# A change to a kernel

A Trainium2 kernel in raw Bass. Each change is traced through the code before it is run; then its result is given, and at the end why.

## The inputs

From the reference program:

~~~python
D_MODEL = 1024
BATCH = 1
SEQ = 512
DEPTH = 1
POOL_WIDTH = D_MODEL // 2
POOL_WINDOWS = (2, 4, 8, 16)
N_POOL_GROUPS = len(POOL_WINDOWS)
POOL_GROUP = POOL_WIDTH // N_POOL_GROUPS
N_HEADS = 8
HEAD_DIM = 64
ATTN_WIDTH = N_HEADS * HEAD_DIM
MOBA_BLOCK = 256
MOBA_TOPK = 3
Q_CHUNK = 32
D_FF = 4 * D_MODEL
N_BRANCHES = 2
IN_WIDTH = POOL_WIDTH + 3 * ATTN_WIDTH + N_BRANCHES * D_MODEL
EPS = 1e-6
NEG = -1e30
DEPTH_2 = 2
N_MIXERS = 2
N_DIFF_LAYERS = (DEPTH_2 + 1) // 2
N_SWA_LAYERS = DEPTH_2 // 2
DIFF_HEADS = 8
DIFF_HEAD_DIM = D_MODEL // DIFF_HEADS // 2
DIFF_Q_BLOCK = 128
SWA_Q_HEADS = 16
SWA_KV_HEADS = 4
SWA_GROUP = SWA_Q_HEADS // SWA_KV_HEADS
SWA_HEAD_DIM = D_MODEL // SWA_Q_HEADS
WINDOW = 128
SWA_BLOCK = WINDOW
ROPE_DIM = 64
ROPE_THETA = 10000.0
D_FF_2 = 2816
CONV_WIDTH = 3
PLE_DIM = 256
_drawn_inputs = setup_inputs
def setup_inputs(seed=0):
    out = dict(first_inputs(seed))
    for name, value in second_inputs(seed + 1).items():
        if name != "x":
            out[name + "_2"] = value
    return out
def setup_inputs(seed=0):
    import zlib
    import numpy as np
    out = dict(_drawn_inputs(seed))
    spreads = {}
    factors = {'norm_mix_pre': 3.202,
     'b_gate': 25.634,
     'pool_scale': 11.615,
     'norm_mix_post': 11.205,
     'norm_mlp_pre': 17.527,
     'norm_mlp_post': 13.638,
     'ple_norm_2': 52.101,
     'diff_lambda_2': 5.525,
     'diff_subln_2': 9.155,
     'swa_sinks_2': 29.904,
     'ffn_conv_b_2': 14.106,
     'attn_norm_2': 2.691,
     'ffn_norm_2': 5.331}
    for name, (base, spread) in spreads.items():
        noise = np.random.default_rng([zlib.crc32(name.encode()), seed]).standard_normal(out[name].shape)
        drawn = base * np.exp(spread * noise) if base else spread * noise
        out[name] = __import__('jax').numpy.asarray(drawn.astype(out[name].dtype))
    for name, factor in factors.items():
        out[name] = (out[name] * factor).astype(out[name].dtype)
    return out
~~~

## The kernel

This version passes the check below. Parts that the changes do not touch are left out, as marked.

~~~python
from contextlib import ExitStack
import numpy as np
import concourse.bass as bass
from concourse import mybir
F = mybir.dt.float32
R = mybir.dt.float32r
I32 = mybir.dt.int32
ACT = mybir.ActivationFunctionType
ALU = mybir.AluOpType
AX = mybir.AxisListType.X
S = 512
NC = 8
EPS = 1e-6
# ... lines 14 to 33 left out
    def mark(self, key, by=1):
        self.n += by
        self.at[key] = self.n
        return self.sem, by
# ... lines 38 to 40 left out
    def wait_ge(self, signal, key):
        value = 0 if isinstance(self.e, Count) else signal.at[key]
        if self.seen.get(signal.name, 0) < value:
            self.seen[signal.name] = value
            self.e.wait_ge(signal.sem, value)
class Count:
    def wait_ge(self, *a, **k):
        return self
    then_inc = dma_start = matmul = transpose = activation = tensor_tensor = tensor_scalar = wait_ge
    scalar_tensor_tensor = tensor_tensor_reduce = tensor_copy = stream_shuffle = reciprocal = wait_ge
    reduce_max = reduce_sum = memset = affine_select = wait_ge
class Pool:
    def __init__(self, views):
        self.views, self.free = dict(enumerate(views)), [(i, ()) for i in range(len(views))]
    def get(self):
        assert self.free, "no buffer is free"
        i, events = self.free.pop(0)
        return i, self.views[i], tuple(events)
# ... lines 59 to 67 left out
        self.free = [x for x in self.free if x[0] < first]
        assert len(gone) == len(self.views) - first
        for i, _ in gone:
            del self.views[i]
        return tuple(t for _, ts in gone for t in ts)
# ... lines 73 to 89 left out
class Machine:
    def __init__(self, nc, ctx):
        def sb(name, shape, dt):
            return ctx.enter_context(nc.sbuf_tensor(name, shape, dt))
# ... lines 94 to 105 left out
        self.sm = sb("sm", [128, 96], F)
# ... lines 107 to 110 left out
        self.banks = [ctx.enter_context(nc.psum_tensor(f"b{i}", [128, S], F)) for i in range(8)]
        self.lam = self.sm[:, 92:93]
# ... lines 113 to 115 left out
    def sig(self, name):
        return self.signals.setdefault(name, Signal(name))
    def hl(self, i):
        return self.ra[:, i, 0, :], self.ra[:, i, 1, :]
    def vc(self, name, i):
        return self.vec[:, V_COLS[name] + i:V_COLS[name] + i + 1]
STB = 7
# ... lines 123 to 131 left out
def sync_program(e, m, table):
    w = Lane(e)
    for n, (kind, a) in enumerate(table):
# ... lines 135 to 139 left out
        elif kind == "weights":
            slot, src, split_of_slot, landed = a
            if split_of_slot is not None:
                w.wait_ge(*split_of_slot)
            e.dma_start(m.raw[:, slot, :, :].rearrange("p a b -> p (a b)"), src).then_inc(*landed.mark(n, 16))
        elif kind == "store":
            dst, src, scaled, stored = a
            w.wait_ge(*scaled)
# ... lines 148 to 150 left out
def gpsimd_program(e, m, table):
    w = Lane(e)
    w_high, w_low, low, els = (m.sig(k) for k in ("w_high", "w_low_p", "low_p", "elem_p"))
    for n, (kind, a) in enumerate(table):
        if kind == "constants":
            e.memset(m.ident[:, :], 0.0).then_inc(*els.mark((n, 0)))
            e.memset(m.ones[:, :], 1.0).then_inc(*els.mark((n, 1)))
            w.wait_ge(els, (n, 0))
            e.affine_select(out=m.ident[:, :], in_=m.ident[:, :], compare_op=ALU.not_equal, fill=1.0, base=0,
                            pattern=[[-1, 128]], channel_multiplier=1).then_inc(*els.mark(n))
        elif kind == "split":
            src, (wh, wl), landed, unit_used = a
            w.wait_ge(*landed)
# ... lines 164 to 174 stand in the diff
            w.wait_ge(*sum_ready)
            e.tensor_tensor(m.ssq[:, :], m.ssq[:, :], q, ALU.add).then_inc(*els.mark(n))
        elif kind == "rope" and a[6] == "p":
            sh, t1, sr = a[0], a[1], a[5]
            w.wait_ge(m.sig("rope_v"), (n, 0))
            w.wait_ge(*a[9])
            e.tensor_tensor(sh, sh, sr, ALU.mult).then_inc(*els.mark((n, 0)))
            w.wait_ge(m.sig("rope_v"), (n, 1))
            w.wait_ge(els, (n, 0))
            e.tensor_tensor(t1, t1, sh, ALU.add).then_inc(*els.mark(n))
        elif kind == "silu":
            z, y, conv = a
            w.wait_ge(m.sig("act"), n)
            e.tensor_tensor(y, y, z, ALU.mult).then_inc(*els.mark(n))
def scalar_program(e, m, table):
    w = Lane(e)
    w_high, high, square, act, soft = (m.sig(k) for k in ("w_high", "high", "square", "act", "soft_a"))
    for n, (kind, a) in enumerate(table):
        if kind == "split":
            src, (wh, wl), landed, unit_used = a
            w.wait_ge(*landed)
            if unit_used is not None:
# ... lines 197 to 206 stand in the diff
        elif kind == "input_high":
            uh, src, g, made, free = a
            for t in made + free:
                w.wait_ge(*t)
            e.activation(uh, src, ACT.Copy, scale=g).then_inc(*high.mark(n))
        elif kind == "square_first":
            src, made, sum_free = a
# ... lines 214 to 216 left out
        elif kind == "square_add":
            q, free, src, _, made, sum_ready = a
# ... lines 219 to 221 left out
        elif kind == "copy_rb":
            spread_done, free = a
            w.wait_ge(*spread_done)
            for t in free:
                w.wait_ge(*t)
            e.activation(m.rb[:, :], m.banks[STB][:, :], ACT.Copy).then_inc(*act.mark(n))
        elif kind == "sine":
            dst, r, reduced, which = a
# ... lines 230 to 242 stand in the diff
            e.activation(p, p, ACT.Exp, bias=nm, scale=sl, accum_out=su).then_inc(*soft.mark((n, 0)))
            if es is not None:
                e.activation(es, sink, ACT.Exp, bias=nm).then_inc(*soft.mark((n, 1)))
        elif kind == "turn_high":
            dst, src, turned, free = a
            w.wait_ge(*turned)
            for t in free:
                w.wait_ge(*t)
            e.activation(dst, src, ACT.Copy).then_inc(*high.mark(n))
        elif kind == "out_high":
            oh, src, pv_done = a
            w.wait_ge(*pv_done)
            e.activation(oh, src, ACT.Copy).then_inc(*high.mark(n))
        elif kind == "gate":
            z, b, rb, bias, free, mm_done = a
            w.wait_ge(m.sig("evac"), n)
            e.activation(z, z, ACT.Sigmoid, bias=bias).then_inc(*act.mark(n))
        elif kind == "copy_out":
# ... lines 261 to 264 left out
            e.activation(dst, m.banks[b][:, :], ACT.Copy).then_inc(*act.mark(n))
        elif kind == "relu2":
            z, b, rb, free, mm_done = a
            w.wait_ge(m.sig("evac"), n)
            e.activation(z, z, ACT.Square).then_inc(*act.mark(n))
        elif kind == "lambda":
            z, landed = a
            w.wait_ge(m.sig("stat_v"), (n, 1))
            e.activation(z[:, 386:388], z[:, 384:386], ACT.Exp).then_inc(*act.mark(n))
# ... lines 274 to 279 left out
        elif kind == "conv_one":
# ... lines 281 to 284 left out
            e.activation(y, z, ACT.Identity, scale=mid, bias=cb).then_inc(*act.mark(n))
# ... lines 286 to 289 left out
        elif kind == "ple":
            j, b, z, y, rb, copied, free, h_done, mm_done = a
            w.wait_ge(m.sig("evac"), (n, 0))
            e.activation(z, z, ACT.Sigmoid).then_inc(*act.mark(n))
def tensor_program(e, m, table):
    w = Lane(e)
    mm, score, turned, pv, stat = (m.sig(k) for k in ("mm", "score", "turned", "pv", "stat_t"))
    for n, (kind, a) in enumerate(table):
# ... lines 298 to 332 left out
        elif kind == "pv":
# ... lines 334 to 336 left out
            first = True
            for k, (_, kt, lo, hi) in enumerate(parts):
# ... lines 339 to 344 left out
                first = False
# ... lines 346 to 354 left out
        elif kind == "spread":
            col, rooted, free = a
# ... lines 357 to 359 left out
            for q in range(4):
                x = e.matmul(m.banks[STB][:, 128 * q:128 * q + 128],
                             m.sm[:, col + q:col + q + 1].to_broadcast([128, 128]), m.ident[:, :],
                             start=True, stop=True)
            x.then_inc(*stat.mark(n))
        elif kind == "pool_mm":
# ... lines 366 to 368 left out
            ps = m.banks[b][:, :]
            e.matmul(ps, pwh[:, cs], gh, start=True, stop=False)
            e.matmul(ps, pwh[:, cs], gl, start=False, stop=False)
            e.matmul(ps, pwl[:, cs], gh, start=False, stop=True).then_inc(*mm.mark((n, 0)))
def vector_program(e, m, table):
    w = Lane(e)
    evac, low, soft, els, stat, rope = (m.sig(k) for k in ("evac", "low_v", "soft_v", "elem_v", "stat_v", "rope_v"))
    banks = m.banks
    for n, (kind, a) in enumerate(table):
        if kind == "hold" and a[0] == "dve":
# ... lines 379 to 389 stand in the diff
            for t in made + free:
                w.wait_ge(*t)
            e.scalar_tensor_tensor(out=ul, in0=src, scalar=g, in1=uh.bitcast(F), op0=ALU.mult,
                                   op1=ALU.subtract).then_inc(*low.mark(n))
        elif kind == "square_add" and a[3] == "v":
            q, free, src, _, made, sum_ready = a
            w.wait_ge(m.sig("square"), n)
# ... lines 397 to 408 stand in the diff
            e.tensor_scalar(y.bitcast(I32), m.smi[:, :], -1.0, float(0x5F3759DF), ALU.mult,
                            ALU.add).then_inc(*stat.mark((n, 2)))
            k = 2
            for _ in range(3):
                w.wait_ge(stat, (n, k))
                e.tensor_tensor(s, y, y, ALU.mult).then_inc(*stat.mark((n, k + 1)))
# ... lines 415 to 418 left out
                e.scalar_tensor_tensor(out=y, in0=s, scalar=1.5, in1=y, op0=ALU.add,
# ... lines 420 to 422 left out
        elif kind == "angles":
            ang, n1, nh, r, free, landed, shift, add = a
# ... lines 425 to 431 left out
            e.tensor_scalar(n1, ang, float(1 / TWO_PI), shift, ALU.mult, ALU.add).then_inc(*rope.mark((n, 2)))
            w.wait_ge(rope, (n, 2))
            e.tensor_scalar(n1, n1, MAGIC, None, ALU.add).then_inc(*rope.mark((n, 3)))
            w.wait_ge(rope, (n, 3))
            e.tensor_scalar(n1, n1, MAGIC, None, ALU.subtract).then_inc(*rope.mark((n, 4)))
            w.wait_ge(rope, (n, 4))
            e.tensor_scalar(nh, n1, 2.0 ** -12, MAGIC, ALU.mult, ALU.add).then_inc(*rope.mark((n, 5)))
            w.wait_ge(rope, (n, 5))
            e.tensor_scalar(nh, nh, MAGIC, None, ALU.subtract).then_inc(*rope.mark((n, 6)))
            w.wait_ge(rope, (n, 6))
            e.scalar_tensor_tensor(out=n1, in0=nh, scalar=-4096.0, in1=n1, op0=ALU.mult,
                                   op1=ALU.add).then_inc(*rope.mark((n, 7)))
            src, k = ang, 7
            for cc in (C1, C2, C3):
                w.wait_ge(rope, (n, k))
                e.scalar_tensor_tensor(out=r, in0=nh, scalar=-4096.0 * cc, in1=src, op0=ALU.mult,
                                       op1=ALU.add).then_inc(*rope.mark((n, k + 1)))
                w.wait_ge(rope, (n, k + 1))
                e.scalar_tensor_tensor(out=r, in0=n1, scalar=-cc, in1=r, op0=ALU.mult,
                                       op1=ALU.add).then_inc(*rope.mark((n, k + 2)))
                src, k = r, k + 2
            w.wait_ge(rope, (n, k))
            e.tensor_scalar(r, r, add, None, ALU.add).then_inc(*rope.mark((n, k + 1)))
            w.wait_ge(rope, (n, k + 1))
            e.tensor_scalar(r, r, 3.1415925, -3.1415925, ALU.min, ALU.max).then_inc(*rope.mark(n))
        elif kind == "sine":
            dst, r, reduced, which = a
            if which:
# ... lines 460 to 490 stand in the diff
            for t in free:
                w.wait_ge(*t)
            e.tensor_tensor_reduce(p, banks[b][:, 0:nk], mk, 1.0, -BIG, ALU.add, ALU.max,
                                   mx).then_inc(*soft.mark(n))
        elif kind == "bias":
            nm, mx, s8, sl, made = a
            w.wait_ge(*made)
            e.tensor_scalar(nm, mx, s8, -sl, ALU.max, ALU.mult).then_inc(*soft.mark(n))
        elif kind == "add_sink":
            su, es, made = a
            w.wait_ge(*made)
            e.tensor_tensor(su, su, es, ALU.add).then_inc(*soft.mark(n))
        elif kind == "normalize":
            p, su, inverse = a
            w.wait_ge(*inverse)
            e.tensor_scalar(p, p, su, 1.0, ALU.mult, ALU.mult).then_inc(*soft.mark(n))
        elif kind in ("turn_low", "out_low"):
            dl, dh, src, rounded = a
            w.wait_ge(*rounded)
            e.tensor_tensor(dl, src, dh.bitcast(F), ALU.subtract).then_inc(*low.mark(n))
        elif kind == "scaled_out":
# ... lines 512 to 516 left out
            e.tensor_tensor(z, banks[b][:, :], m.rb[:, :], ALU.mult).then_inc(*evac.mark(n))
# ... lines 518 to 525 left out
        elif kind == "rope":
            sh, t1, b, mm_done, cr, sr, eng, f1, f2, folded = a
# ... lines 528 to 530 left out
            e.stream_shuffle(sh, banks[b][:, :], SWAP).then_inc(*rope.mark((n, 0)))
# ... lines 532 to 534 left out
            e.tensor_tensor(t1, banks[b][:, :], cr, ALU.mult).then_inc(*rope.mark((n, 1)))
            if eng == "v":
# ... lines 537 to 539 left out
                e.tensor_tensor(t1, t1, sh, ALU.add).then_inc(*rope.mark(n))
        elif kind == "double":
# ... lines 542 to 545 left out
            e.tensor_tensor(dst[:, width:S], src[:, width:S], src[:, 0:S - width], ALU.add).then_inc(*els.mark((n, 0)))
            e.tensor_copy(dst[:, 0:width], src[:, 0:width]).then_inc(*els.mark(n))
        elif kind == "mean":
# ... lines 549 to 553 left out
            e.tensor_tensor(dst[:, 0:16], dst[:, 0:16], x[:, 0:16], ALU.subtract).then_inc(*els.mark((n, 1)))
            e.scalar_tensor_tensor(out=dst[:, 16:S], in0=src[:, 16:S], scalar=1.0 / (2 << g), in1=x[:, 16:S],
                                   op0=ALU.mult, op1=ALU.subtract).then_inc(*els.mark(n))
        elif kind == "pool_scale":
# ... lines 558 to 561 left out
            e.tensor_scalar(z, banks[b][:, :], m.vc("pool_scale", g), None, ALU.mult).then_inc(*evac.mark(n))
        elif kind == "gate":
            z, b, rb, bias, free, mm_done = a
# ... lines 565 to 568 left out
            e.tensor_tensor(z, banks[b][:, :], m.rb[:, :], ALU.mult).then_inc(*evac.mark(n))
        elif kind == "gated":
# ... lines 571 to 573 left out
            e.tensor_tensor(z, banks[b][:, :], z, ALU.mult).then_inc(*evac.mark(n))
        elif kind == "merge":
# ... lines 576 to 578 left out
            e.tensor_tensor(z, z, z0, ALU.add).then_inc(*els.mark(n))
        elif kind == "residual_norm":
# ... lines 581 to 587 left out
            e.scalar_tensor_tensor(out=hk, in0=z, scalar=gain, in1=hk, op0=ALU.mult,
                                   op1=ALU.add).then_inc(*els.mark(n))
# ... lines 590 to 597 left out
        elif kind == "accumulate":
# ... lines 599 to 601 left out
            e.tensor_tensor(dst, banks[b][:, :], dst, ALU.add).then_inc(*evac.mark(n))
        elif kind == "lambda":
# ... lines 604 to 609 left out
            e.reduce_sum(z[:, 384:386], z[:, 256:384].rearrange("p (a b) -> p a b", b=64),
                         AX).then_inc(*stat.mark((n, 1)))
            w.wait_ge(m.sig("act"), n)
            e.tensor_tensor(m.lam, z[:, 387:388], z[:, 386:387], ALU.subtract).then_inc(*stat.mark((n, 2)))
            w.wait_ge(stat, (n, 2))
            e.tensor_scalar(m.lam, m.lam, -0.2, None, ALU.add).then_inc(*stat.mark((n, 3)))
# ... lines 616 to 625 left out
        elif kind == "residual":
# ... lines 627 to 631 left out
            e.tensor_tensor(hk, src, hk, ALU.add).then_inc(*evac.mark(n))
        elif kind == "out_copy":
# ... lines 634 to 637 left out
            e.tensor_copy(z, banks[b][:, :]).then_inc(*evac.mark(n))
# ... lines 639 to 644 left out
        elif kind == "conv_two":
            y, z, left, right, one, times = a
            w.wait_ge(*one)
            e.scalar_tensor_tensor(out=y[:, 1:S], in0=z[:, 0:S - 1], scalar=left, in1=y[:, 1:S], op0=ALU.mult,
                                   op1=ALU.add).then_inc(*els.mark((n, 0)))
            w.wait_ge(els, (n, 0))
            e.scalar_tensor_tensor(out=y[:, 0:S - 1], in0=z[:, 1:S], scalar=right, in1=y[:, 0:S - 1], op0=ALU.mult,
                                   op1=ALU.add).then_inc(*els.mark((n, 1)))
# ... lines 653 to 659 left out
        elif kind == "ple":
# ... lines 661 to 665 left out
            e.tensor_tensor(z, banks[b][:, :], m.rb[:, :], ALU.mult).then_inc(*evac.mark((n, 0)))
            w.wait_ge(m.sig("act"), n)
# ... lines 668 to 672 left out
            e.tensor_tensor(m.h[:, j, :], m.h[:, j, :], z, ALU.add).then_inc(*evac.mark(n))
        elif kind == "final":
# ... lines 675 to 678 left out
            e.scalar_tensor_tensor(out=m.h[:, k, :], in0=m.h[:, k, :], scalar=m.vc("final", k),
                                   in1=banks[STB][:, :], op0=ALU.mult, op1=ALU.mult).then_inc(*els.mark(n))
class Schedule:
# ... lines 682 to 685 left out
    def row(self, kind, *args):
        self.rows.append((kind, args))
        return len(self.rows) - 1
    def done(self, engine, name, key):
        self.last[engine] = (self.m.sig(name), key)
        return self.last[engine]
    def now(self, engine):
        return (self.last[engine],) if engine in self.last else ()
def build(sc, m, A, out):
    h, fa, sm, banks, vec, hl, vc = m.h, m.fa, m.sm, m.banks, m.vec, m.hl, m.vc
    row, done, now, plan = sc.row, sc.done, sc.now, sc.plan
# ... lines 697 to 702 left out
    bank_free = [()] * 8
# ... lines 704 to 709 left out
    def put_weights(k):
        slot = k % NP
        name, i = plan[k]
        sig = m.sig(f"raw{slot}")
# ... lines 714 to 749 left out
    def linear(name, G, K, rhs, ntiles, evac, lb, first=0, hooks=None, order=None):
        kk = 4 // G
        base = first * K // 4
        step = 0
        for g in range(ntiles // G):
# ... lines 755 to 762 left out
            for ku in range(K // kk):
                u, parts, split_done = next_unit(name, order[ku] if order else base + g * (K // kk) + ku)
                for q in range(kk):
# ... lines 766 to 774 left out
                    if k == K - 1:
                        for j, b in enumerate(bs):
                            bank_free[b] = evac(first + g * G + j, b, (m.sig("mm"), (n, j)))
# ... lines 778 to 780 left out
    def run(gen):
        for _ in gen:
            pass
    clock = [0]
    def outputs(name, part, ready, evac, opens):
        def one(i):
            return linear(name, 2, 8, part, 2, evac, [2 * i, 2 * i + 1], first=2 * i,
                          order=[3 * i, 3 * i + 1, 3 * i + 2, 9 + i])
        gens = [one(i) for i in range(len(opens))]
        for i, g in enumerate(gens):
            while clock[0] < opens[i] or None in (bank_free[2 * i], bank_free[2 * i + 1]):
# ... lines 792 to 795 left out
                next(g)
                yield
                yield
        while not ready(7):
            yield
        for g in gens:
            for _ in g:
# ... lines 803 to 815 stand in the diff
        return stat["cols"][col][0]
    def spread(col, rooted):
        n = row("spread", col, rooted, bank_free[STB])
        bank_free[STB] = None
        return done("pe", "stat_t", n)
    def add_square(src, made, eng="v"):
        if stat["n"] == 0:
            n = row("square_first", src, tuple(made), stat["sum_free"])
            stat["sum"] = done("ac", "square", n)
        else:
            i, q, free = T.get()
            n = row("square_add", q, free, src, eng, tuple(made), stat["sum"])
            done("ac", "square", n)
            stat["sum"] = done("ve", "elem_v", n) if eng == "v" else done("gp", "elem_p", n)
            T.release(i, stat["sum"])
        stat["n"] += 1
    def cols_now():
        assert stat["n"] == NC
        stat["root"] = rstd_cols(m.ssq, (stat["sum"],), 1024.0, 0)
        stat["sum_free"] = now("pe")
        stat["n"] = 0
    def spread_now():
# ... lines 838 to 840 left out
        bank_free[STB] = (stat["rb"],)
    nin = [0]
    def load(dst, src, *before):
        sig = m.sig(f"in{nin[0]}")
# ... lines 845 to 860 left out
    def make_u(k, gain, free, eng="v"):
# ... lines 862 to 871 left out
    made = [0]
# ... lines 873 to 918 left out
    def attention(kind, nun, spu, lat_t, lat_v, Q, KT, VT, span, O, gen, rate, PTb):
# ... lines 920 to 922 left out
        def at(slot, f, pri=1):
            order[0] += 1
            acts.setdefault(slot, []).append((pri, order[0], f))
        P = [[fa[:, 4 * b + i, :] for i in range(4)] for b in range(2)]
        p_free = {}
# ... lines 928 to 932 left out
        def s_tile(t, i, comp=None):
# ... lines 934 to 937 left out
            if comp is not None:
                rw = krow = 64 * comp
            assert rw == krow
            n = row("score", b, hi - lo, (qh, ql), (kh, kl), rw, i, lo, bank_free[b], (*qt, *kt_))
            bank_free[b] = None
            return b, hi - lo, done("pe", "score", n)
        def soft(t, i):
            k = (t % 2) * 4 + i
# ... lines 946 to 974 stand in the diff
                return bias, expo, norm1, norm2, norm3
            base = 24 + 4 * k
            mx, nm, su, es = (sm[:, base + z:base + z + 1] for z in range(4))
            lo, hi = span(i)
            a = P[t % 2][i][:, 0:hi - lo]
            b, nk, ts = s_tile(t, i)
            off = moff(i)
            n = row("mask_max", a, b, nk, m.mask[:, off:off + nk], mx, ts, (*p_free.get(k, ()), *free2))
            v = done("ve", "soft_v", n)
            bank_free[b] = (v,)
# ... lines 985 to 988 left out
            def bias():
                d["m"] = done("ve", "soft_v", row("bias", nm, mx, s8, sl, v))
            def expo():
                if kind == "moba":
                    n = row("exp", a, nm, sl, su, None, None, d["m"])
                    d["x"] = done("ac", "soft_a", (n, 0))
                else:
                    n = row("exp", a, nm, sl, su, es, vc("sinks", t), d["m"])
                    d["x"] = done("ac", "soft_a", (n, 1))
            def norm1():
                if kind != "moba":
                    d["x"] = done("ve", "soft_v", row("add_sink", su, es, d["x"]))
# ... lines 1001 to 1007 left out
        def turn(t, i):
# ... lines 1009 to 1023 left out
            def low():
# ... lines 1025 to 1028 left out
        def pv(t, pr):
# ... lines 1030 to 1034 left out
            parts = []
# ... lines 1036 to 1047 left out
        def start(slot, t, i):
            bias, expo, norm1, norm2, norm3 = soft(t, i)
# ... lines 1050 to 1063 left out
        while slot <= max(acts):
            slot_now[0] = clock[0] = slot
            for _ in range(rate(slot)):
# ... lines 1067 to 1070 left out
            todo = acts.get(slot, [])
# ... lines 1072 to 1076 left out
        return (*now("pe"), *now("ve"), *now("ac"))
    def v_tile(dst, b, tok):
        i, z, free = T.get()
        v = done("ve", "evac", row("scaled_out", z, b, stat["rb"], free, tok))
        def turn_v():
            tb = rot(tbk)
            x = done("pe", "turned", row("turn", tb, z, 4, bank_free[tb], (v,)))
            T.release(i, x)
            vtoks[dst] = split(hl(dst), banks[tb][:, :], (x,))
# ... lines 1086 to 1092 stand in the diff
        eng = eng or "p"
        n = row("rope", sh, t1, b, tok, cr, sr, eng, f1, f2, t_cr[0])
        done("ve", "rope_v", (n, 1))
# ... lines 1096 to 1102 stand in the diff
        later(parts)
        return ((m.sig("rope_v"), (n, 1)),)
    t_cr = [None]
    QK = X0
    VV = X0 + 4
    OO = X0 + 6
    PY = X0 + 10
    PT1 = X0 + 14
    qk_tok = {}
    def moff(i):
        return 384 - 128 * i
    def evac_q1(j):
        def f(_, b, tok):
            i, z, free = T.get()
            v = done("ve", "evac", row("scaled_q", z, b, vc("qs", j), stat["rb"], free, tok))
            def parts():
                y = split(hl(QK + (j % 2) * 2), z, (v,), eng="p", free=now("pe"))
                T.release(i, *y)
                qk_tok[("q", j)] = y
            later(parts)
            return (v,)
        return f
    def evac_k1(j):
        def f(_, b, tok):
            i, z, free = T.get()
            v = done("ve", "evac", row("scaled_out", z, b, stat["rb"], free, tok))
            def parts():
# ... lines 1130 to 1135 left out
    def evac_v(dst, key):
        def f(_, b, tok):
            v, turn_v = v_tile(dst, b, tok)
            turns.append((turn_v, key))
            return (v,)
        return f
# ... lines 1142 to 1144 left out
    def evac_p(g, b, tok):
# ... lines 1146 to 1158 left out
        def parts():
# ... lines 1160 to 1181 left out
    evac_first = (evac_v(VV, ("v", 0, VV)), evac_q1(0), evac_k1(0), lambda _, b, t: evac_p(0, b, t))
# ... lines 1183 to 1190 left out
    def O1(t, pv_done, sched):
        j, r = t // 2, 64 * (t % 2)
        oh, ol = (z[r:r + 64, :] for z in hl(OO + j))
        src = banks[obk][r:r + 64, :]
        hi = done("ac", "high", row("out_high", oh, src, pv_done))
        def low():
# ... lines 1197 to 1210 left out
    for _ in range(6):
# ... lines 1212 to 1323 left out
        i, z, free = T.get()
# ... lines 1325 to 1329 left out
    for b in range(NB + 1):
        if b < NB:
            run(linear("w_up", 4, 8, rhs_u, 4, evac_up(b), LB7, first=4 * b,
                       hooks={0: start_hooks(True), 2: {1: rope_table(0, 0.25, float(np.pi / 2))},
                              4: {1: rope_table(1, 0.0, 0.0)}, 6: {1: small_consts}}.get(b)))
        if b >= 1:
            rh = lambda k, b=b: (*hl(a_slot(b - 1, k)), a_tok[(b - 1, k)])
            run(linear("w_down", 1, 4, rh, 8, lambda j, bk, t, b=b: evac_acc(
                b == 1, b == NB, lambda q: add_square(y_chunk(q), (y_tok[q],)))(j - 8 * (b - 1), bk, t),
                LB7, first=8 * (b - 1)))
            a_free[b - 1] = now("pe")
    stat["rb_free"] = now("ve")
    post_norm("mlp_post", ("attn", 0), now("pe"))
    def begin():
        spread_now()
        n = row("fold_rope", stat["rb"], tuple(t_rope))
        t_cr[0] = done("ve", "rope_v", n)
    QK, VV, OO, PT2 = X0, X0 + 4, X0 + 6, X0 + 14
    o_tok2 = {}
    def resid(nxt, free):
        def f(j, b, tok):
            v = done("ve", "evac", row("residual", h[:, j, :], banks[b][:, :], (tok,), h_tok[j]))
            h_tok[j] = (v,)
            later(lambda: later_u(j, nxt, free))
            return (v,)
        return f
    def later_u(j, nxt, free):
        bg.insert(min(1, len(bg)), make_u(j, (nxt[0], nxt[1] + j), free))
    ev_o = [None]
    def proj2(hd):
# ... lines 1360 to 1366 stand in the diff
            for _ in linear(name, 1, 8, rhs_u, 1, ev, LB2, first=hd - (2 if name == "d_q" else 1)):
                n += 1
# ... lines 1369 to 1377 stand in the diff
        for j in range(1, 8):
            yield from proj2(j)
        flush_turns()
        ev_o[0] = resid(("ffn", 0), now("pe"))
        yield from outputs("d_o", lambda k: (*hl(OO + k), o_tok2[k]), lambda k: k in o_tok2, ev_o[0], (0, 64, 68))
    ahead = gen2()
# ... lines 1384 to 1389 stand in the diff
        bank_free[obk] = (z_t,)
        d = {}
# ... lines 1392 to 1399 stand in the diff
            d["w"] = done("ve", "elem_v", row("out_scale", z, s, z_t))
            bank_free[STB] = (d["w"],)
        def parts():
            o_tok2[t] = split(hl(OO + t), z, (d["w"],))
            T.release(i, *o_tok2[t])
        for k, f in ((1, square), (2, stats), (4, scale), (5, parts)):
            sched(k, f)
    attention("diff", 8, 8, 4, 3,
              lambda t: (*hl(QK + (t % 2) * 2), 0, qk_tok[("q2", t)]),
              lambda t: (*hl(QK + (t % 2) * 2 + 1), 0, qk_tok[("k2", t)]),
              lambda t: (*hl(VV + t % 2), qk_tok[("v", t, VV + t % 2)]),
              lambda i: (0, S), O2, ahead, lambda s: 1 if s < 8 else 3 if s < 64 else 2, PT2)
    flush()
    stat["rb_free"] = now("ve")
    run(linear("d_o", 2, 8, lambda k: (*hl(OO + k), o_tok2[k]), 2, ev_o[0], LB7, first=6))
    flush()
    def ffn2(l, nxt_gain):
        gv = {}
        def evac_conv(b, val, ntile):
            def f(j, bk, tok):
# ... lines 1420 to 1422 left out
                i, z, f1 = T.get()
                q = (j - 4 * b)
                v = done("ve", "evac", row("scaled_out", z, bk, stat["rb"], f1, tok))
# ... lines 1426 to 1449 left out
                if len(tiles) == ntile:
                    ts = list(tiles)
# ... lines 1452 to 1471 left out
        for b in range(NBK + 1):
            if b < NBK:
# ... lines 1474 to 1477 left out
                run(linear(f"f_g{l}{sfx}", G, 8, rhs_u, G, lambda j, bk, t: evac_conv(b, False, G)(j + off, bk, t), LB7,
                           first=fst, hooks=start_hooks() if b == 0 else None))
                run(linear(f"f_v{l}{sfx}", G, 8, rhs_u, G, lambda j, bk, t: evac_conv(b, True, G)(j + off, bk, t), LB7,
                           first=fst))
            if b >= 1:
                K = 4 if b - 1 < 5 else 2
# ... lines 1484 to 1531 left out
    QK, KK, VV, OO, PT3 = X0, X0 + 2, X0 + 4, 0, X0 + 6
# ... lines 1533 to 1535 left out
    evac_first = [evac_v(VV + j, ("v", j, VV + j)) for j in range(2)]
# ... lines 1537 to 1539 left out
    def proj_q(j):
        yield from linear("s_q", 1, 8, rhs_u, 1, lambda _, b, t: rope_tile(
            QK + j % 2, b, t, lambda: now("pe"), lambda y: qk_tok.update({("q3", j): y})),
            LB2, first=j, hooks={3: flush_turns})
# ... lines 1544 to 1553 left out
    for _ in range(7):
# ... lines 1555 to 1580 left out
def lay(w, G):
    K, N = w.shape
# ... lines 1583 to 1591 left out
def half_interleave(w):
    K, N = w.shape
    return w.reshape(K, N // 64, 2, 2, 16).transpose(0, 1, 3, 2, 4).reshape(K, N)
SWA_ORDER = [4 * (2 * (j // 4) + r) + j % 4 for j in range(8) for r in range(2)]
def columns(v):
    v = v.reshape(-1, v.shape[-1])
    return np.concatenate([r.reshape(-1, 128).T for r in v], axis=1)
def shape_constants():
# ... lines 1600 to 1603 left out
    hd = 2 * np.arange(4)[None, :] + (p // 64)[:, None]
# ... lines 1605 to 1677 left out
~~~

## The check

Each version is built for the chip and then run in the instruction-level simulator with its race detector on. The run must end, and the outputs must be finite and agree with the reference within bounds. A version can fail by a data race, a semaphore race, a deadlock, NaN or inf, wrong values, a read of memory that it has not written, or a refusal by the build. The simulator fills memory that was never written with NaN and refuses most reads of bytes that still belong to an earlier tile.

## Change 1, to the kernel above

~~~diff
--- before.py
+++ after.py
@@ -164,11 +164,15 @@
             w.wait_ge(w_high, n)
             e.tensor_tensor(wl, src, wh.bitcast(F), ALU.subtract).then_inc(*w_low.mark(n))
         elif kind == "parts" and a[2] == "p":
-            (dh, dl), src, _, made, free = a
+            (dh, dl), src, _, made, free, scale = a
             for t in made + free:
                 w.wait_ge(*t)
             w.wait_ge(m.sig("high"), n)
-            e.tensor_tensor(dl, src, dh.bitcast(F), ALU.subtract).then_inc(*low.mark(n))
+            if scale == 1.0:
+                e.tensor_tensor(dl, src, dh.bitcast(F), ALU.subtract).then_inc(*low.mark(n))
+            else:
+                e.scalar_tensor_tensor(out=dl, in0=src, scalar=scale, in1=dh.bitcast(F), op0=ALU.mult,
+                                       op1=ALU.subtract).then_inc(*low.mark(n))
         elif kind == "square_add" and a[3] == "p":
             q, free, src, _, made, sum_ready = a
             w.wait_ge(m.sig("square"), n)
@@ -197,10 +201,10 @@
                 w.wait_ge(*unit_used)
             e.activation(wh, src, ACT.Copy).then_inc(*w_high.mark(n))
         elif kind == "parts":
-            (dh, dl), src, _, made, free = a
+            (dh, dl), src, _, made, free, scale = a
             for t in made + free:
                 w.wait_ge(*t)
-            e.activation(dh, src, ACT.Copy).then_inc(*high.mark(n))
+            e.activation(dh, src, ACT.Copy, scale=scale).then_inc(*high.mark(n))
         elif kind == "hold" and a[0] == "act":
             for t in a[1]:
                 w.wait_ge(*t)
@@ -230,13 +234,12 @@
             w.wait_ge(*reduced)
             e.activation(dst, r, ACT.Sin).then_inc(*act.mark(n))
         elif kind == "exp_diff":
-            parts, nm, su, bias_done = a
-            w.wait_ge(*bias_done)
-            for c, (b, dst, free) in enumerate(parts):
+            for c, (b, dst, nm, su, max_done, free) in enumerate(a):
+                w.wait_ge(*max_done)
                 for t in free:
                     w.wait_ge(*t)
-                e.activation(dst, m.banks[b][:, :], ACT.Exp, bias=nm[:, c:c + 1], scale=0.125,
-                             accum_out=su[:, c:c + 1]).then_inc(*soft.mark((n, c)))
+                e.activation(dst, m.banks[b][:, :], ACT.Exp, bias=nm,
+                             accum_out=su).then_inc(*soft.mark((n, c)))
         elif kind == "exp":
             p, nm, sl, su, es, sink, bias_done = a
             w.wait_ge(*bias_done)
@@ -379,11 +382,15 @@
             for t in a[1]:
                 w.wait_ge(*t)
         elif kind == "parts" and a[2] == "v":
-            (dh, dl), src, _, made, free = a
+            (dh, dl), src, _, made, free, scale = a
             for t in made + free:
                 w.wait_ge(*t)
             w.wait_ge(m.sig("high"), n)
-            e.tensor_tensor(dl, src, dh.bitcast(F), ALU.subtract).then_inc(*low.mark(n))
+            if scale == 1.0:
+                e.tensor_tensor(dl, src, dh.bitcast(F), ALU.subtract).then_inc(*low.mark(n))
+            else:
+                e.scalar_tensor_tensor(out=dl, in0=src, scalar=scale, in1=dh.bitcast(F), op0=ALU.mult,
+                                       op1=ALU.subtract).then_inc(*low.mark(n))
         elif kind == "input_low":
             (uh, ul), src, g, rounded, made, free = a
             w.wait_ge(*rounded)
@@ -397,12 +404,17 @@
             w.wait_ge(*sum_ready)
             e.tensor_tensor(m.ssq[:, :], m.ssq[:, :], q, ALU.add).then_inc(*els.mark(n))
         elif kind == "columns":
-            D, col, sm_free = a[3], a[4], a[5]
+            D, col, sm_free, eps = a[3], a[4], a[5], a[6]
             x, y, s = m.sm[:, col + 4:col + 8], m.sm[:, col:col + 4], m.sm[:, col + 8:col + 12]
             w.wait_ge(m.sig("stat_t"), n)
             for t in sm_free:
                 w.wait_ge(*t)
-            e.tensor_scalar(x, banks[STB][:, 0:4], 1.0 / D, EPS, ALU.mult, ALU.add).then_inc(*stat.mark((n, 0)))
+            if eps is None:
+                e.tensor_scalar(x, banks[STB][:, 0:4], 1.0 / D, EPS, ALU.mult, ALU.add).then_inc(*stat.mark((n, 0)))
+            else:
+                w.wait_ge(*eps[1])
+                e.scalar_tensor_tensor(out=x, in0=banks[STB][:, 0:4], scalar=1.0 / D, in1=eps[0], op0=ALU.mult,
+                                       op1=ALU.add).then_inc(*stat.mark((n, 0)))
             w.wait_ge(stat, (n, 0))
             e.tensor_scalar(m.smi[:, :], x.bitcast(I32), 1, None, ALU.arith_shift_right).then_inc(*stat.mark((n, 1)))
             w.wait_ge(stat, (n, 1))
@@ -460,31 +472,30 @@
                 w.wait_ge(m.sig("act"), n)
                 e.tensor_scalar(dst, dst, m.vc("sgn", 0), None, ALU.mult).then_inc(*rope.mark(n))
         elif kind == "row_max":
-            mx, b, score_done, free = a
+            nm, b, score_done, free = a
             w.wait_ge(*score_done)
             for t in free:
                 w.wait_ge(*t)
-            e.reduce_max(mx, banks[b][:, :], AX).then_inc(*soft.mark(n))
-        elif kind == "bias_diff":
-            nm, mx, made = a
-            w.wait_ge(*made)
-            e.tensor_scalar(nm, mx, -0.125, None, ALU.mult).then_inc(*soft.mark(n))
+            e.reduce_max(nm, banks[b][:, :], AX, negate=True).then_inc(*soft.mark(n))
         elif kind == "reciprocal":
             su, summed = a
             w.wait_ge(*summed)
             e.reciprocal(su, su).then_inc(*soft.mark(n))
-        elif kind == "lambda_scale":
-            su, made = a
-            w.wait_ge(*made)
-            e.tensor_scalar(su, su, m.lam, None, ALU.mult).then_inc(*soft.mark(n))
+        elif kind == "sum_ratio":
+            su, su1, inverse = a
+            w.wait_ge(*inverse)
+            e.tensor_scalar(su, su, m.lam, su1, ALU.mult, ALU.mult).then_inc(*soft.mark(n))
         elif kind == "combine":
-            pa, pb, su, inverse, scaled = a
-            w.wait_ge(*inverse)
-            e.tensor_scalar(pa, pa, su[:, 0:1], None, ALU.mult).then_inc(*soft.mark((n, 0)))
-            w.wait_ge(soft, (n, 0))
+            pa, pb, ratio, scaled = a
             w.wait_ge(*scaled)
-            e.scalar_tensor_tensor(out=pa, in0=pb, scalar=su[:, 1:2], in1=pa, op0=ALU.mult,
+            e.scalar_tensor_tensor(out=pa, in0=pb, scalar=ratio, in1=pa, op0=ALU.mult,
                                    op1=ALU.add).then_inc(*soft.mark(n))
+        elif kind == "eps_sums":
+            dst, sums, summed = a
+            for t in summed:
+                w.wait_ge(*t)
+            e.scalar_tensor_tensor(out=dst, in0=sums, scalar=EPS, in1=sums, op0=ALU.mult,
+                                   op1=ALU.mult).then_inc(*soft.mark(n))
         elif kind == "mask_max":
             p, b, nk, mk, mx, score_done, free = a
             w.wait_ge(*score_done)
@@ -803,13 +814,13 @@
                 yield
     T = Pool([m.tmp[:, i, :] for i in range(NT)])
     T.lend([m.gbuf[:, i, :] for i in range(4)])
-    def split(dst, src, made, eng="v", free=()):
-        n = row("parts", dst, src, eng, tuple(made), tuple(free))
+    def split(dst, src, made, eng="v", free=(), scale=1.0):
+        n = row("parts", dst, src, eng, tuple(made), tuple(free), scale)
         done("ac", "high", n)
         return (done("ve", "low_v", n) if eng == "v" else done("gp", "low_p", n),)
     stat = dict(n=0, rb_free=(), sum_free=(), cols={})
-    def rstd_cols(src, made, D, col):
-        n = row("columns", src, tuple(made), bank_free[STB], D, col, stat["cols"].get(col, ()))
+    def rstd_cols(src, made, D, col, eps=None):
+        n = row("columns", src, tuple(made), bank_free[STB], D, col, stat["cols"].get(col, ()), eps)
         done("pe", "stat_t", n)
         bank_free[STB] = ((m.sig("stat_v"), (n, 0)),)
         stat["cols"][col] = (done("ve", "stat_v", n),)
@@ -946,29 +957,31 @@
             free2 = p_free.get((k, "s"), ())
             d = {}
             if kind == "diff":
-                base = 24 + 8 * (k % 4)
+                base = 24 + 4 * k
                 a = P[t % 2][i]
                 ti, pb, tfree = T.get()
-                mx, nm, su = (sm[:, base + 2 * z:base + 2 * z + 2] for z in range(3))
+                su = (sum1(t, i), sm[:, base + 2:base + 3])
                 parts = []
                 for comp in range(2):
                     b, nk, ts = s_tile(t, i, comp)
-                    n = row("row_max", mx[:, comp:comp + 1], b, ts, free2)
-                    v = done("ve", "soft_v", n)
-                    parts.append((b, (a, pb)[comp], (p_free.get(k, ()), tfree)[comp]))
+                    nm = sm[:, base + comp:base + comp + 1]
+                    v = done("ve", "soft_v", row("row_max", nm, b, ts, free2))
+                    parts.append((b, (a, pb)[comp], nm, su[comp], v,
+                                  (p_free.get(k, ()) + sum1_free.get(t % 2, ()), tfree)[comp]))
                 def bias():
-                    d["m"] = done("ve", "soft_v", row("bias_diff", nm, mx, v))
+                    pass
                 def expo():
-                    n = row("exp_diff", parts, nm, su, d["m"])
+                    n = row("exp_diff", *parts)
                     d["x"] = done("ac", "soft_a", (n, 1))
-                    for c, (b, _, _) in enumerate(parts):
-                        bank_free[b] = ((m.sig("soft_a"), (n, c)),)
+                    sum1_tok[t] = sum1_tok.get(t, ()) + (d["x"],)
+                    for c, part in enumerate(parts):
+                        bank_free[part[0]] = ((m.sig("soft_a"), (n, c)),)
                 def norm1():
-                    d["r"] = done("ve", "soft_v", row("reciprocal", su, d["x"]))
+                    d["r"] = done("ve", "soft_v", row("reciprocal", su[1], d["x"]))
                 def norm2():
-                    d["l"] = done("ve", "soft_v", row("lambda_scale", su[:, 1:2], d["r"]))
+                    d["l"] = done("ve", "soft_v", row("sum_ratio", su[1], su[0], d["r"]))
                 def norm3():
-                    v = done("ve", "soft_v", row("combine", a, pb, su, d["r"], d["l"]))
+                    v = done("ve", "soft_v", row("combine", a, pb, su[1], d["l"]))
                     T.release(ti, v)
                     p_free[(k, "s")] = (v,)
                     p_tok[(t, i)] = v
@@ -1086,7 +1099,7 @@
             bank_free[tb] = vtoks[dst]
         return v, turn_v
     vtoks = {}
-    def rope_tile(dst, b, tok, free, done_f, eng=None):
+    def rope_tile(dst, b, tok, free, done_f, eng=None, scale=1.0):
         i, sh, f1 = T.get()
         j, t1, f2 = T.get()
         first = eng is not None
@@ -1096,7 +1109,7 @@
         g = done("ve", "rope_v", n) if eng == "v" else done("gp", "elem_p", n)
         T.release(i, g)
         def parts():
-            y = split(hl(dst), t1, (g,), eng="v" if first else "p", free=free())
+            y = split(hl(dst), t1, (g,), eng="v" if first else "p", free=free(), scale=scale)
             T.release(j, *y)
             done_f(y)
         later(lambda: None)
@@ -1360,7 +1373,8 @@
         base = QK + (hd % 2) * 2
         n = 0
         for name, ev in ((
-            ("d_q", lambda _, b, t: rope_tile(base, b, t, lambda: now("pe"), lambda y: qk_tok.update({("q2", hd): y}))),
+            ("d_q", lambda _, b, t: rope_tile(base, b, t, lambda: now("pe"), lambda y: qk_tok.update({("q2", hd): y}),
+                                            scale=0.125)),
             ("d_k", lambda _, b, t: rope_tile(base + 1, b, t, lambda: now("pe"), lambda y: qk_tok.update({("k2", hd): y}))),
             ("d_v", evac_v(VV + hd % 2, ("v", hd, VV + hd % 2))),
         )[1 if hd == 1 else 0:]):
@@ -1369,9 +1383,9 @@
                 if n % 8 == 3:
                     flush_turns()
                 yield
-    rt2 = lambda dst, d, eng=None: lambda _, b, t: rope_tile(dst, b, t, tuple, lambda y: qk_tok.update({d: y}), eng)
-    evac_first = (evac_v(VV, ("v", 0, VV)), rt2(QK, ("q2", 0), "p"), rt2(QK + 1, ("k2", 0), "v"),
-                  rt2(QK + 2, ("q2", 1)))
+    rt2 = lambda dst, d, eng, scale: lambda _, b, t: rope_tile(dst, b, t, tuple, lambda y: qk_tok.update({d: y}), eng, scale)
+    evac_first = (evac_v(VV, ("v", 0, VV)), rt2(QK, ("q2", 0), "p", 0.125), rt2(QK + 1, ("k2", 0), "v", 1.0),
+                  rt2(QK + 2, ("q2", 1), None, 0.125))
     run(linear("d_first", 4, 8, rhs_u, 4, lambda j, b, t: evac_first[j](0, b, t), [0, 1, 2, 3],
                hooks={6: cols_now, 7: begin}))
     def gen2():
@@ -1384,6 +1398,10 @@
     for _ in range(8):
         next(ahead)
     flush()
+    sum1_tok, sum1_free = {}, {}
+    def sum1(t, i):
+        c = 56 + 4 * (t % 2) + i
+        return sm[:, c:c + 1]
     def O2(t, pv_done, sched):
         i, z, f1 = T.get()
         z_t = done("ve", "evac", row("out_copy", z, obk, pv_done, f1))
@@ -1392,8 +1410,11 @@
         def square():
             d["j"], d["q"], f2 = T.get()
             d["a"] = done("ac", "square", row("square_of", d["q"], z, z_t, f2))
+            c = 56 + 4 * (t % 2)
+            d["e"] = done("ve", "soft_v", row("eps_sums", sm[:, 64:68], sm[:, c:c + 4], sum1_tok[t]))
+            sum1_free[t % 2] = (d["e"],)
         def stats():
-            d["v"] = rstd_cols(d["q"], (d["a"],), 128.0, 12)
+            d["v"] = rstd_cols(d["q"], (d["a"],), 128.0, 12, (sm[:, 64:68], d["e"]))
             T.release(d["j"], *now("pe"))
         def scale():
             s = spread(12, d["v"])
~~~

### Trace

1. The hunks in order.
 - Pool `parts`: a sixth field `scale`; if not 1.0, `scalar_tensor_tensor` writes `dl`.
 - Scalar `parts`: `ACT.Copy` takes `scale=scale`.
 - Scalar `exp_diff`: two six-field parts, each waiting on its own `max_done`; bias is `nm`, scale is gone.
 - Vector `parts`: same as on Pool.
 - `columns`: an optional `eps` operand and its wait.
 - `row_max` negates; `bias_diff` goes; `lambda_scale` becomes `sum_ratio`; `combine` loses its first multiply; `eps_sums` is new.
 - `split` and `rstd_cols` gain default arguments.
 - `soft`, diff branch: `base = 24 + 4 * k`, first sums in `sum1(t, i)`.
 - `rope_tile`, `proj2`, `rt2`: 0.125 on q only.
 - `sum1` at sm columns 56..63, `eps_sums` at 64..67, O2 passes them on.

2. Scaling of q. Old exponent: 0.125*s - 0.125*max. Now the q halves are `Copy(0.125*z)` and `0.125*z - dh`, which sum to 0.125*z exactly up to the low rounding, since 0.125 is a power of two. The score bank holds 0.125*s, `row_max` with `negate=True` gives -max of that, and Exp uses scale 1. Does every q get the factor? Head 0 is `rt2(QK, ..., "p", 0.125)`, head 1 `rt2(QK + 2, ..., None, 0.125)`, and heads 2..7 go through `d_q` in `proj2`, where the slice `[1 if hd == 1 else 0:]` skips `d_q` only for head 1. K has 1.0 in both places. Consistent.

3. Operand legality of the Pool instruction. For heads 1..7 `split` uses eng "p", so Pool runs `scalar_tensor_tensor` with `in0=t1` in SBUF, `dh.bitcast(F)` in SBUF, output `dl` in SBUF. No PSUM operand, which the Trainium skill's PSUM page forbids to GpSimd. The skill does not say whether this two-operation form is accepted on GpSimd; the passing Pool program's arithmetic rows show only `tensor_tensor`. This stays a small residual risk. The waits on `made`, `free` and `high` precede both branches, and the mark is the same.

4. Is the algebra of the normalization right? Old: A/s1 + lam*B/s2. `reciprocal` now makes 1/s2, `sum_ratio` makes (1/s2)*lam*s1, `combine` makes A + B*lam*s1/s2, which is s1 times the old row. `turn` and `pv` are linear, so z for that token is s1 times the old one. `columns` computes sum(z^2)/128 + eps[0], where eps[0] = (s1*EPS)*s1. Root of s1^2*(mean + EPS) gives 1/s1 times the old factor, and `out_scale` cancels it. The sum is over the 128 rows of the head for each token, as before.

5. Does the column order match? `sum1(t, i)` is column 56+4*(t%2)+i with queries 128i+p on partition p. `spread` places column q at tokens 128q..128q+127, so column q of the stats bank is the same token block. `eps_sums` copies the order of 56..59 or 60..63 to 64..67. Shapes [128,4] agree with `x` and `banks[STB][:, 0:4]`; one PSUM input and one SBUF input is legal.

6. Space in sm. k = (t%2)*4+i runs 0..7, base 24..52. Columns base, base+1 and base+2 reach 54. Sums take 56..63, eps 64..67, lam is 92, the stat groups 0..11 and 12..23. No printed use overlaps, and the tensor has 96 columns.

7. Ordering in `exp_diff`. Each `row_max` has its own `soft_v` token in the part. Component 0 waits its own, component 1 its own. Both sums: `accum_out` writes column 56+ and base+2. Token `d["x"]` is (n,1), and the same lane's (n,0) increment comes before it, so `reciprocal`, which waits (n,1), also covers the first sum read by `sum_ratio`; ScalarE is strict FIFO by the Trainium skill's TensorE page. `sum_ratio` waits on the reciprocal, as a same-engine read-after-write needs by the skill's VectorE page. `combine` waits on `sum_ratio`. A and B were written before `d["x"]`. Closed.

8. Reuse of nm and the second sum. For t=2, i=0 (k=0), `free2` is `p_free[(0,"s")]`, the `combine` of t=0. That combine is after both exps through `d["x"]`, so the DVE write of nm follows the ACT read. The ACT write of base+2 waits on `max_done`, which follows that combine.

9. Reuse of the first sum. Exps of t=2 overwrite 56..59, read by `eps_sums` of t=0. The part's free list holds `sum1_free.get(t % 2, ())`, fetched when `soft` is called. Question: is `square` of t-2 emitted before `soft(t, 0)`? With 8 slots per unit, tiles two slots apart, latencies 4 and 3, unit 0 would finish its tiles at slot 6, turn at 10, pv at 13, and `square` one slot later at 14; unit 2 begins at 16. The exact placement in `start` is left out, so the margin is a reckoning of about two slots. If it holds, the token is present. For t=7 the numbers shift by 40 equally: unit 5 squares near 54, unit 7 begins at 56. Two buffers fit the two-unit lifetime.

10. Does `eps_sums` have all four sums? `sum1_tok[t]` is appended in each `expo`; O2 runs after pv of all four tiles, so four tokens exist and each is waited on. The 64..67 buffer is single: `columns` of t reads it, then later `columns` steps wait on `stat (n,0)` before `eps_sums` of t+1, later in DVE order, can write. `columns` waits on `eps[1]`, closing the read-after-write.

11. Removed waits. `bias_diff` carried the wait on the row max, which is now direct. `bank_free` for the two banks is still set at (n,c) from `part[0]`. `bias()` returning nothing leaves no missing key, since `d["m"]` is not read in the diff branch. `sum1` and both dictionaries are assigned before `attention("diff", ...)` runs. Unpackings match: six in `parts`, six per `exp_diff` entry, seven in `columns`, with default None for other callers.

12. Numeric range. Unnormalized rows have s1 between 1 and 512, so z and its square stay far from overflow; relative accuracy of the high/low split is unchanged. eps*s1^2 is at least 1e-6, so the root never sees zero.

13. Weighing. No certain fault was met. The riskiest new access is the ACT write of `sum1(t, i)` against the DVE `eps_sums` of t-2, closed by `sum1_free.get(t % 2, ())` provided the slot reckoning holds; second is the Pool `scalar_tensor_tensor`. The forecast is a pass.

Verdict before the run: it passes the check (chance of passing: 80 in 100).

### Result

The version was refused by the build.

~~~text
ValueError: I-1418: Engine Pool is invalid for TensorScalarPtr instruction. Must be DVE. A scalar_tensor_tensor runs only on the Vector engine (DVE), and the compiler refuses the program. Use nc.vector.scalar_tensor_tensor
  line 1695, in kernel: program(nc, aps, out)
  line 86, in program: block.gpsimd(lambda e: gpsimd_program(e, m, table))
  line 86, in <lambda>: block.gpsimd(lambda e: gpsimd_program(e, m, table))
  line 174, in gpsimd_program: e.scalar_tensor_tensor(out=dl, in0=src, scalar=scale, in1=dh.bitcast(F), op0=ALU.mult,
~~~

## Trying a fix

Step 3 left this open: it passed the operands of Pool's `scalar_tensor_tensor` but called its acceptance on GpSimd a residual risk, and I-1418 refuses exactly that call, line 174 in `gpsimd_program`. Scaled q parts must go to the Vector engine; `split` decides this for every caller.

~~~diff
--- before.py
+++ after.py
@@ -165,13 +165,9 @@
             e.tensor_tensor(wl, src, wh.bitcast(F), ALU.subtract).then_inc(*w_low.mark(n))
         elif kind == "parts" and a[2] == "p":
-            (dh, dl), src, _, made, free, scale = a
+            (dh, dl), src, _, made, free, _ = a
             for t in made + free:
                 w.wait_ge(*t)
             w.wait_ge(m.sig("high"), n)
-            if scale == 1.0:
-                e.tensor_tensor(dl, src, dh.bitcast(F), ALU.subtract).then_inc(*low.mark(n))
-            else:
-                e.scalar_tensor_tensor(out=dl, in0=src, scalar=scale, in1=dh.bitcast(F), op0=ALU.mult,
-                                       op1=ALU.subtract).then_inc(*low.mark(n))
+            e.tensor_tensor(dl, src, dh.bitcast(F), ALU.subtract).then_inc(*low.mark(n))
         elif kind == "square_add" and a[3] == "p":
             q, free, src, _, made, sum_ready = a
@@ -816,4 +812,6 @@
     T.lend([m.gbuf[:, i, :] for i in range(4)])
     def split(dst, src, made, eng="v", free=(), scale=1.0):
+        if scale != 1.0:
+            eng = "v"
         n = row("parts", dst, src, eng, tuple(made), tuple(free), scale)
         done("ac", "high", n)
~~~

Pool issues no `scalar_tensor_tensor` any more. A q split with 0.125 gets a "v" row, and DVE waits on `made`, `free` and `high` before reading `t1`; its returned `low_v` token guards both the score and the release of `t1`. Rows stay in table order, so no circular wait is added. What remains is what the refusal may have hidden: `negate=True` on `reduce_max`, unprinted uses of sm columns 56 to 67, and step 9's slot reckoning. A pass is more likely than not. Chance of passing: 82 in 100.

The patched version passed the check.

The run confirms that the patched version builds and passes the check, but it was not run on a chip. The patch cures the fault. It gives up Pool's work on the low parts of q for heads 1 to 7; head 0 was on Vector already. "must go to the Vector engine" is too strong: a `t1` scaled beforehand could keep Pool's `tensor_tensor`. No other printed Pool row needs mending.

## Why change 1 failed

The rule comes from the build's message: the Vector engine alone has this instruction, wherever its operands lie. Before the change, the Pool `parts` branch held only a `tensor_tensor` subtraction, so the `eng` argument could name either engine. The new `else:` made that choice matter. `rt2(QK + 2, ("q2", 1), None, 0.125)` and the `d_q` tiles in `proj2` leave `first` false, so they reach the Pool branch with 0.125.

On a chip. The build refuses this version, so no program exists and nothing reaches a chip.

The trace in hindsight. Step 3 went wrong. It found the instruction and its operands, then called its acceptance "a small residual risk". SBUF operands settled only the PSUM rule; whether the engine has the instruction stayed open, yet step 13 ranked it second and forecast a pass. The printed code gave a hint: every printed `scalar_tensor_tensor` call of the kernel before the change stands in `vector_program`, and the Pool program's arithmetic rows use `tensor_tensor`. That is only a hint; the builder's rule decides.

Step 9's slot numbers for `square` rest on lines left out, as the step admits. The patched version keeps the `sum1_free` wait and the unit schedule, and the simulator showed no fault there. It also keeps the algebra of steps 4 and 5, and its outputs agreed with the reference.

To carry over. When a change adds an instruction kind to an engine's program, check that this engine accepts that kind at all, apart from its operands: `scalar_tensor_tensor` is Vector-only. Then follow the `eng` argument to see which rows reach the new branch.
